# A change to a kernel

A Trainium2 kernel in raw Bass. Each change is traced through the code before it is run; then its result is given, and at the end why.

## The inputs

From the reference program:

~~~python
D_MODEL = 1024
BATCH = 1
SEQ = 512
DEPTH = 2
GRID_W = 64
CTX_LEN = 256
D_MIX = D_MODEL
D_FOURIER = D_MIX // 2
FOURIER_GROUPS = 8
FOURIER_GW = D_FOURIER // FOURIER_GROUPS
D_MLSTM = D_MIX - D_FOURIER
MLSTM_HEADS = 4
MLSTM_HD = D_MLSTM // MLSTM_HEADS
N_GATE = 4 * MLSTM_HEADS
D_IN = D_FOURIER + 2 * D_MLSTM + N_GATE
CONV_K = 3
CHUNK = 128
D_FF = 2816
N_MOD = 9
FFN_RES = 0.5
EPS = 1e-6
kernel_name = "hybrid_fourier_mlstm_macaron_dit"
_drawn_inputs = setup_inputs
def setup_inputs(seed: int = 0) -> dict:
    key = jax.random.key(seed)
    ks = jax.random.split(key, 20)
    nrm = lambda k, shape, s: jax.random.normal(k, shape, jnp.float32) * s
    forget_bias = jnp.linspace(3.0, 6.0, MLSTM_HEADS, dtype=jnp.float32)
    gb = nrm(ks[14], (DEPTH, 4, MLSTM_HEADS), 0.1)
    gb = gb + jnp.stack([jnp.zeros_like(forget_bias), forget_bias,
                         jnp.zeros_like(forget_bias), forget_bias])[None]
    return {
        "x": nrm(ks[0], (BATCH, SEQ, D_MODEL), 1.0),
        "c": nrm(ks[1], (BATCH, D_MODEL), 1.0),
        "ctx": nrm(ks[2], (BATCH, CTX_LEN, D_MODEL), 1.0),
        "c_ctx": nrm(ks[3], (D_MODEL,), 1.0),
        "w_ada": nrm(ks[4], (DEPTH, D_MODEL, N_MOD * D_MODEL), 0.5 * D_MODEL ** -0.5),
        "b_ada": nrm(ks[5], (DEPTH, N_MOD * D_MODEL), 0.02),
        "norm_w": 1.0 + nrm(ks[6], (DEPTH, 6, D_MODEL), 0.05),
        "w_ff_in": nrm(ks[7], (DEPTH, 2, D_MODEL, 2 * D_FF), D_MODEL ** -0.5),
        "w_ff_out": nrm(ks[8], (DEPTH, 2, D_FF, D_MODEL), D_FF ** -0.5),
        "w_in": nrm(ks[9], (DEPTH, D_MODEL, D_IN), D_MODEL ** -0.5),
        "w_fmix": nrm(ks[10], (DEPTH, FOURIER_GROUPS, FOURIER_GW, FOURIER_GW), FOURIER_GW ** -0.5),
        "conv_w": nrm(ks[11], (DEPTH, CONV_K, CONV_K, D_MLSTM), (CONV_K * CONV_K) ** -0.5),
        "conv_b": nrm(ks[12], (DEPTH, D_MLSTM), 0.02),
        "w_qkv": nrm(ks[13], (DEPTH, 3, MLSTM_HEADS, MLSTM_HD, MLSTM_HD), MLSTM_HD ** -0.5),
        "gate_b": gb,
        "mlstm_norm_w": 1.0 + nrm(ks[15], (DEPTH, D_MLSTM), 0.05),
        "w_out": nrm(ks[16], (DEPTH, D_MIX, D_MODEL), D_MIX ** -0.5),
    }
def setup_inputs(seed=0):
    import zlib
    import numpy as np
    out = dict(_drawn_inputs(seed))
    spreads = {}
    factors = {'conv_b': 3.072, 'mlstm_norm_w': 4.469}
    for name, (base, spread) in spreads.items():
        noise = np.random.default_rng([zlib.crc32(name.encode()), seed]).standard_normal(out[name].shape)
        drawn = base * np.exp(spread * noise) if base else spread * noise
        out[name] = __import__('jax').numpy.asarray(drawn.astype(out[name].dtype))
    for name, factor in factors.items():
        out[name] = (out[name] * factor).astype(out[name].dtype)
    return out
~~~

## The kernel

This version passes the check below. Parts that the changes do not touch are left out, as marked.

~~~python
from contextlib import ExitStack, contextmanager
import numpy as np
import concourse.bass as bass
from concourse import mybir
F32 = mybir.dt.float32
F32R = mybir.dt.float32r
BF16 = mybir.dt.bfloat16
ALU = mybir.AluOpType
ACT = mybir.ActivationFunctionType
AX_X = mybir.AxisListType.X
P = 128
D = 1024
KC = D // P
# ... lines 14 to 20 left out
GW = 384
GT = GW // P
SLOT = 2048
HB = 512
# ... lines 25 to 29 left out
HG = FC * GW
A_H = XN
A_YS = A_H + 8 * GW
# ... lines 33 to 38 left out
A_CONV = A_H + HG + 8 * GW
# ... lines 40 to 113 left out
def build(nc, x_in, w_ada0, w_ada_t, c_row_in, norm_w, w_ff_in, w_ff_out, w_in, w_gates, w_out, w_qkv, cvec_in, gate_b_in,
          b_col_in, nw_col_in, convw_in, convb_in, hn_w_in, fmix_in, dft_l_in, dft_c_in, dft_g_in, tri_in, out):
    ctx = ExitStack()
    with ctx:
# ... lines 118 to 125 left out
        hj_hi = [sb(f"hj_hi{i}", [P, GW], F32R) for i in range(4)]
        hj_lo = [sb(f"hj_lo{i}", [P, GW], F32R) for i in range(4)]
# ... lines 128 to 130 left out
        acc = sb("acc", [P, 2, HB])
# ... lines 132 to 135 left out
        ident = sb("ident", [P, P])
# ... lines 137 to 144 left out
        m_scale = sb("m_scale", [P, KC, 2])
        m_shift = sb("m_shift", [P, KC, 2])
# ... lines 147 to 152 left out
        ps = ctx.enter_context(nc.psum_tensor("ps", [P, 8, 512], F32))
# ... lines 154 to 173 left out
        def in_parts(sub, groups):
            if not sub["final"]:
                return [(2 * g, 0, g * GW, GW) for g in groups]
# ... lines 177 to 179 left out
        def gate_out(sub, f, part):
            b, col, _, wd = part
# ... lines 182 to 195 left out
        xab = at(A_XAB, NT * P).rearrange("p (t n) -> p t n", t=NT)
        place = {"gate": A_GATE, "head": A_HEAD}
        def small(n, which="gate", end=A_DFTG):
            place[which] += n
            assert place[which] <= end
            return at(place[which] - n, n)
        ab = at(A_GATE, 256)
        g16 = small(NT * 16)
        g_abs = small(48).rearrange("p (a h) -> p a h", h=4)
        lfs = small(64).rearrange("p (d k h) -> p d k h", d=2, k=8)
        igs = small(64).rearrange("p (d k h) -> p d k h", d=2, k=8)
        b_tok = small(64)
        r_tok = small(64)
        r_row = small(P)
        cm_row = small(P)
        m_row = small(P)
        nm_row = small(P)
        d_row = small(P)
        rw_row = small(P)
        p0 = small(6 * 64)
        rmax0, btot0, m0, mprev0, mlast0, dec0 = (p0[0:1, 64 * i:64 * i + 64] for i in range(6))
        cols = small(4)
        dec = small(64)
        em_arg = small(64)
        wi, em, wst = (small(48).rearrange("p (d t h) -> p d t h", d=2, t=NT) for _ in range(3))
        def head(n):
            return small(n, "head", XN)
        qT, kT = head(TOK), head(TOK)
        ktok = head(TOK).rearrange("p (t n) -> p t n", t=NT)
        vtok = head(NT * HV).rearrange("p (t n) -> p t n", t=NT)
        wv = head(NT * HV).rearrange("p (t n) -> p t n", t=NT)
        wt = head(TOK).rearrange("p (t n) -> p t n", t=NT)
        cst = head(NT * HV).rearrange("p (k n) -> p k n", k=NT)
        num = wv
        bn = small(NT * 6).rearrange("p (t n) -> p t n", t=NT)
        mv = small(NT * 2).rearrange("p (t n) -> p t n", t=NT)
        den = small(4 * NT).rearrange("p (a t) -> p a t", a=4)
        def hsum(h):
# ... lines 234 to 240 stand in the diff
            "y_sq y_done std1 x_new std2 rs2 xs xT modded xn_hi xn_done "
            "gated gate_in dft_in rows_sb rows_mm out_dma dve act_ms act_ms2 "
            "win_evac mix_const g_cp g_tok g_abs g_exp g_ln g_lf g_b g_r g_rT g_rmx g_rr g_m g_dec g_bc g_rows g_T g_arg g_w "
            "ab_mm ab_sb fold folded xab_mm xab_sb f_mm f_sb conv conv_silu "
            "qkv_mm qkv_sb st_mm mb_mm wt_sb wv_sb cloc_mm cst_sb p_sb io_mm comb hvar hstd hn hnT mix_done"
        ).split():
            S[name] = ctx.enter_context(nc.semaphore("s_" + name))
        S["ada_first"] = [ctx.enter_context(nc.semaphore(f"s_ada_first{i}")) for i in range(4)]
        S["ada0_raw"] = [ctx.enter_context(nc.semaphore(f"s_ada0_raw{i}")) for i in range(8)]
        N_SLOTS = SUBS[-1]["slot"] + SUBS[-1]["in_slots"] + SUBS[-1]["k_slots"]
        block = ctx.enter_context(nc.Block())
        def in_steps(sub, loop, per):
            n0 = sub["slot"]
            done = LEAD
            for l, h0, count in sub["ada_in"]:
                with loop(count, per[0]) as i:
                    for s in range(2):
                        yield (i * 2 + (done + s), i * 2 + (n0 + done + s), i * 2 + (done + s), s, (l, i, h0, l * HALVES + h0),
                               (0, 1))
                done += 2 * count
            if done < FC:
                with loop((FC - done) // 2, per[1]) as i:
                    for s in range(2):
                        yield i * 2 + (done + s), i * 2 + (n0 + done + s), i * 2 + (done + s), s, None, (0, 1)
            for k in range(FC, FC + LEAD):
                half = None
                if sub["ada_tail"]:
                    l, h0 = sub["ada_tail"]
                    half = (l, 0, h0, l * HALVES + h0)
                yield k, n0 + k, k - FC, k % 2, half, (1,)
        def out_steps(sub, g, loop, per):
            k = sub["k_slots"]
            n0 = sub["slot"] + sub["in_slots"] + g * k
            s = 0
            if g == 0:
                if sub["ada_out"]:
                    l, h = sub["ada_out"]
                    for i in range(2):
                        for u in range(4):
                            yield i * 4 + u, n0 + i * 4 + u, i * 4 + u, (l, h + i, l * HALVES + h + i), u, None
                    s = 8
                else:
                    for s in range(2):
                        yield s, n0 + s, s, None, None, None
                    s = 2
            while g == 1 and s < min(norm_stages(sub, 0), k):
                yield s, n0 + s, s, None, None, s
                s += 1
            pairs = (k - 1 - s) // 2
            if pairs > 1:
                with loop(pairs, per) as i:
                    for u in range(2):
                        yield i * 2 + (s + u), i * 2 + (n0 + s + u), s + u, None, None, None
                s += 2 * pairs
            while s < k:
                yield s, n0 + s, s, None, None, None
                s += 1
        def psum_tile(i):
            return ps[:, 2 * i:2 * i + 2, :].rearrange("p b n -> p (b n)")
        def norm_work(sub, g, s):
            n = sub["groups"][g]
            a, b, t, c = s, s - 1, s - 2, s - 3
            lo = c if g == 0 else s - 4
            if sub["kind"] == "ffn" and g == 0 and not sub["final"]:
                t = t // 2 if t % 2 == 0 else -1
                c = lo = c // 2 if c % 2 == 0 else -1
            if sub["kind"] == "mix" and g == 0:
                b, t, c, lo = s, s - 1, s - 1, s - 1
            if sub["final"]:
                b = t = c = lo = -1
            return [i if 0 <= i < n else None for i in (a, b, t, c, lo)]
        def norm_stages(sub, g):
            if sub["kind"] == "ffn" and g == 0 and not sub["final"]:
                return 2 * sub["groups"][g] + 2
            if sub["kind"] == "mix" and g == 0:
                return sub["groups"][g] + 1
# ... lines 317 to 322 stand in the diff
            m, n0 = sub["mix"], sub["slot"]
            outs = tiles_of(sub)
            n_out = sum(sub["groups"])
            ctx_out = n_out == NT
            def evac(ch):
                n = n0 + ch // 2 + (1 if ch >= 4 else 0)
                act.wait_ge(S["w_used"], 2 * n + ch % 2 + 1 + START)
                for g in range(2):
                    w = GW if ch < 4 else sub["groups"][g] * P
                    dst = xmT[:, ch, g * GW:g * GW + w] if ch < 4 else mixT[:, g, ch - 4, 0:w]
                    b = ch % 3
                    src = ps[:, b + 3 * g, 0:w] if ch < 4 or ctx_out else ps[:, b, g * GW:g * GW + w]
                    ins = nc.scalar.activation(dst, src, ACT.Sigmoid if ch >= 8 else ACT.Copy)
                ins.then_inc(S["win_evac"], 1)
            def conv_silu(h):
                act.wait_ge(S["conv"], 4 * m + h + 1)
                nc.scalar.activation(convT[:, h, :], convT[:, h, :], ACT.Silu).then_inc(S["conv_silu"], 1)
            def split(s):
                split_w(n0 + s, (n0 + s) % 2, KC * 16 if s == 2 else SLOT)
            evac(0)
            evac(1)
            split(2)
            evac(2)
            evac(3)
            split(3)
            conv_silu(0)
            split(4)
            evac(4)
            act.wait_ge(S["g_abs"], m + 1)
            nc.scalar.activation(g_abs, g_abs, ACT.Exp, scale=-1.0).then_inc(S["g_exp"], 1)
            act.wait_ge(S["g_exp"], m + 1)
            nc.scalar.activation(g_abs, g_abs, ACT.Ln, bias=ones[:, 0:1]).then_inc(S["g_ln"], 1)
            conv_silu(1)
            evac(5)
            split(5)
            evac(6)
            conv_silu(2)
            evac(7)
            split(6)
# ... lines 362 to 379 left out
            def take(dst, src, scale, signal):
                nc.scalar.activation(dst, src, ACT.Copy, scale=scale).then_inc(S[signal], 1)
            def project(h, a):
                dst, b0 = ((qT, 0), (kT, 2), (ktok, 4), (vtok, 0))[a]
                act.wait_ge(S["qkv_mm"], 4 * (4 * m + h) + a + 1)
                for g in range(2):
                    w = (len(outs[g]) if a == 0 else GT) * P
                    src = ps[:, b0 + g, 0:w]
                    if a < 2:
                        to = dst[:, g * GW:g * GW + w]
# ... lines 390 to 392 left out
                    ins = nc.scalar.activation(to, src, ACT.Copy, scale=float(HD) ** -0.5 if a in (1, 2) else 1.0)
                ins.then_inc(S["qkv_sb"], 1)
            def weights(h, d):
# ... lines 396 to 399 left out
                for t in outs[0] + outs[1]:
                    col = scan_col(d, scan_k(d, t), h)
                    ins = nc.scalar.activation(wt[:, t, :], ps[:, 2 + t // GT, (t % GT) * P:(t % GT + 1) * P], ACT.Exp,
                                               bias=r_tok[:, col:col + 1])
                ins.then_inc(S["wt_sb"], 1)
            for h in range(HEADS):
# ... lines 406 to 418 left out
                nc.scalar.activation(mixT[:, 0, h, :], ps[:, 7, 0:GW], ACT.Copy)
                ins = nc.scalar.activation(mixT[:, 1, h, 0:P], ps[:, 7, GW:512], ACT.Copy)
                if ctx_out:
                    ins = nc.scalar.activation(mixT[:, 1, h, P:GW], ps[:, 6, 0:CTX], ACT.Copy)
# ... lines 423 to 426 left out
                nc.scalar.activation(den[:, 0, 0:n_out], mv[:, 0:n_out, 1], ACT.Sqrt, bias=eps[:, 0:1]).then_inc(S["hstd"], 1)
        def mixer_dve(dve, own, sub, split_w, first_out):
# ... lines 429 to 431 left out
            link = own.link
            g5 = g16.rearrange("p (t d b h) -> p t d b h", t=NT, d=2, b=2)
            v8 = lambda a: a.rearrange("p (d c) -> p d c", d=2)
            def split(s):
                split_w(n0 + s, (n0 + s) % 2, KC * 16 if s == 2 else SLOT)
# ... lines 437 to 455 left out
            def gates_copy():
                dve.wait_ge(S["w_used"], 2 * (n0 + 3) + START)
                nc.vector.tensor_copy(acc[0:16, :, 0:GW], ps[0:16, 6:8, 0:GW]).then_inc(S["g_cp"], 1)
# ... lines 459 to 557 left out
            def combine(h, d):
                md = 2 * (4 * m + h) + d
                dve.wait_ge(S["io_mm"], md + 1)
                for g in range(2):
# ... lines 562 to 567 left out
                    if g == 0:
                        own.mark(ins)
# ... lines 570 to 612 left out
        def head_out(pe, sub, h):
# ... lines 614 to 617 left out
            for t in range(n_out):
                ins = nc.tensor.transpose(ps[:, 6 + t // GT, (t % GT) * P:(t % GT + 1) * P], hsum(h)[:, t, :], ident[:])
            ins.then_inc(S["hnT"], 1)
        def mixer_pe(pe, sub, turn_late, banks_free):
# ... lines 622 to 626 left out
            def chunk(ch, groups):
# ... lines 628 to 634 left out
                for k in range(KC):
                    for i, (w, xx) in enumerate(((hi, xn_hi), (hi, xn_lo), (lo, xn_hi))):
                        for g in groups:
                            wd = GW if ch < 4 or ctx_out else SEQ
                            ins = mm(ps[:, ch % 3 + 3 * g, 0:wd], w[:, k, c * P:(c + 1) * P], xx[:, k, g * GW:g * GW + wd],
# ... lines 640 to 658 left out
            for k in range(KC):
                for i, (xx, w) in enumerate(((xn_hi, hi), (xn_lo, hi), (xn_hi, lo))):
                    for g in range(2):
                        ins = mm(ps[0:16, 6 + g, 0:GW], w[:, k, :], xx[:, k, g * GW:(g + 1) * GW],
# ... lines 663 to 666 left out
            for t in range(NT):
                ins = nc.tensor.transpose(ps[:, 7, t * 16:t * 16 + 16], acc[0:16, t // GT, (t % GT) * P:(t % GT + 1) * P], ident[0:16, 0:16])
# ... lines 669 to 677 left out
            nc.tensor.transpose(ps[0:64, 7, 224:352], r_tok, ident[:]).then_inc(S["g_rT"], 1)
            chunk(7, out_groups)
            pe.wait_ge(S["g_rmx"], m + 1)
            mm(ps[0:1, 7, 352:416], cols[0:64, 2:3], ident[0:64, 0:64], start=True, stop=True).then_inc(S["g_rr"], 1)
# ... lines 682 to 688 left out
            for i, row in enumerate((m_row, d_row, rw_row)):
                ins = nc.tensor.transpose(ps[:, 7, 64 * i:64 * i + 64], row[0:64], ident[0:64, 0:64])
# ... lines 691 to 693 left out
            def project(h, a):
                for g in range(2):
                    if a < 2:
                        w = (len(outs[g]) if a == 0 else GT) * P
                        ins = mm(ps[:, 2 * a + g, 0:w], qkv_w[:, a, h, :], convT[:, h, g * GW:g * GW + w], start=True, stop=True)
# ... lines 699 to 704 left out
            def maxima(h, d):
                for g in range(2):
                    nt = len(outs[g])
                    mm(ps[:, 2 + g, 0:nt * P], ident_bf[:], mask[:, d, :].unsqueeze(1).to_broadcast([P, nt, P]), start=True, stop=False)
                    for i, t in enumerate(outs[g]):
                        col = scan_col(d, scan_k(d, t), h)
                        ins = mm(ps[:, 2 + g, i * P:(i + 1) * P], ident[0:64, col:col + 1].to_broadcast([64, P]), nm_row[0:64],
# ... lines 712 to 787 left out
        def _(sp):
# ... lines 789 to 794 left out
            def unit(count, l, h, u):
                sp.wait_ge(S["ada_used"], 2 * count + START)
                src = w_ada_t[l].rearrange("(h u) p k -> u p h k", u=4)[u, :, bass.ds(h, 1), :].rearrange("p h k -> p (h k)")
                sp.dma_start(acc[:].rearrange("p a n -> p (a n)"), src).then_inc(S["ada_raw"], 16)
# ... lines 799 to 804 left out
            def load_x(tiles, name):
                for t in tiles:
                    sp.dma_start(x[:, t, :], x_in[t]).then_inc(S[name], 16)
            sp.dma_start(cvec[:], cvec_in).then_inc(S["c_in"], 16)
            first_half(0)
            for dst, src in ((b_col[:], b_col_in), (nw_col[:], nw_col_in)):
                sp.dma_start(dst, src).then_inc(S["early_consts"], 16)
# ... lines 812 to 814 left out
            load_x(range(GT), "x_in")
            first_units(3, range(4))
            load(0, 0, w_ff_in[0, 0, 0])
            load_x(range(GT, NT), "x_late")
            load(1, 1, w_ff_in[0, 0, 1])
            for dst, src in ((convw[:], convw_in), (convb[:], convb_in), (hn_w[:], hn_w_in), (tri, tri_in), (gate_b[:], gate_b_in)):
                sp.dma_start(dst, src).then_inc(S["consts"], 16)
# ... lines 822 to 867 left out
        def _(pool):
            nc.gpsimd.memset(ones[:], 1.0)
            nc.gpsimd.memset(eps[:], EPS)
            nc.gpsimd.memset(ident[:], 0.0).then_inc(S["pool_consts"], 1)
            pool.wait_ge(S["pool_consts"], 1)
            nc.gpsimd.affine_select(out=ident[:], in_=ident[:], compare_op=ALU.not_equal, fill=1.0, base=0,
                                    pattern=[[-1, P]], channel_multiplier=1).then_inc(S["pool_consts"], 1)
            steps = Count(pool, S["fold"])
            def fold(sub, h):
# ... lines 877 to 883 left out
                steps.mark(nc.gpsimd.tensor_tensor(fold_tmp[:, P:n - 1], low[:, P + 1:n], low[:, GW - 1:n:-1], ALU.add))
                steps.wait()
                nc.gpsimd.tensor_tensor(lat, low[:, P:0:-1], lat, ALU.subtract)
                steps.mark(nc.gpsimd.tensor_tensor(low[:, n + 1:GW], low[:, n - 1:P:-1], low[:, n + 1:GW], ALU.subtract))
                steps.wait()
                ins = nc.gpsimd.tensor_copy(low[:, 1:n], fold_tmp[:, 0:n - 1])
                if sum(sub["groups"]) == NT:
                    cx, c2 = mixT[:, 1, h, P:GW], fold_tmp[:, n:n + P - 1]
# ... lines 892 to 898 left out
                pool.sem_inc(S["folded"], 1)
            pool.wait_ge(S["x_in"], 16 * GT)
            pool.wait_ge(S["x_late"], 16 * (NT - GT))
# ... lines 902 to 910 left out
        def _(act):
            loop = plain_loop(act)
            def split_w(n, par, width=SLOT):
                if isinstance(n, int) and n >= N_SLOTS:
                    return
                act.wait_ge(S[f"w_raw{par}"], n * 8 + (16 - 8 * par))
                if not isinstance(n, int) or n >= 2:
                    act.wait_ge(S["w_used"], n * 2 - 2 + START)
                nc.scalar.activation(w_hi[par][:, 0:width], raw[par][:, 0:width], ACT.Copy).then_inc(S["w_hi"], 1)
# ... lines 920 to 930 left out
            def stage(sub, g, s):
# ... lines 932 to 935 left out
                if c is not None:
                    prenorm_split(x0 + c, tiles[c], turn_bank(sub["next"], c) if g else 6)
# ... lines 938 to 943 left out
            def prenorm_stat(xi, t, i):
                nc.scalar.activation(dummy, x[:, t, :], ACT.Square, scale=1.0 / 32,
                                     accum_out=stat[:, i, 3:4]).then_inc(S["act_ms2"], 1)
                act.wait_ge(S["act_ms2"], xi + 1)
                nc.scalar.activation(stat[:, i, 4:5], stat[:, i, 3:4], ACT.Sqrt, bias=eps[:, 0:1]).then_inc(S["std2"], 1)
            def prenorm_scale(xi, t, i):
                act.wait_ge(S["rs2"], xi + 1)
                nc.scalar.activation(ys(i), x[:, t, :], ACT.Copy, scale=stat[:, i, 5:6]).then_inc(S["xs"], 1)
            def prenorm_split(xi, t, b):
                act.wait_ge(S["modded"], xi + 1)
                nc.scalar.activation(xn_hi[:, :, t * P:(t + 1) * P], ps[:, b:b + 2, :].rearrange("p b (c w) -> p (b c) w", w=P),
                                     ACT.Copy).then_inc(S["xn_hi"], 1)
            def mean_square(yi, i, src):
                nc.scalar.activation(dummy, src, ACT.Square, scale=1.0 / 32, accum_out=stat[:, i, 0:1]).then_inc(S["y_sq"], 1)
                act.wait_ge(S["y_sq"], yi + 1)
                nc.scalar.activation(stat[:, i, 1:2], stat[:, i, 0:1], ACT.Sqrt, bias=eps[:, 0:1]).then_inc(S["std1"], 1)
            def evacuate(sub, g):
                n_end = sub["slot"] + sub["in_slots"] + (g + 1) * sub["k_slots"]
                for i in range(sub["groups"][g]):
                    if i < sub["groups"][g] - 1:
                        act.wait_ge(S["y_done"], sub["y_done"] + g * (GT - 1) + i + 1)
                    else:
                        act.wait_ge(S["w_used"], 2 * n_end + START)
                    mean_square(sub["y"] + g * GT + i, i, psum_tile(i))
            def load_constants(sub):
                l, j = sub["l"], sub["j"]
                if sub["y"]:
                    act.wait_ge(S["x_new"], sub["y"])
                nw = norm_w[l, 2 * j + 1:2 * j + 2, :]
                for s in range(2):
                    act.dma_start(gate_row[:, s, :], nw.to_broadcast([P, D])).then_inc(S["gate_in"], 16)
                if sub["kind"] == "mix":
                    act.wait_ge(S["xn_done"], sub["xn"])
                    act.dma_start(qkv_w, w_qkv[l].rearrange("a h d e -> d a h e")).then_inc(S["mix_const"], 16)
                    for dst, src in ((fmix_w, fmix_in[l]), (dft_g, dft_g_in), (tri, tri_in)):
                        act.dma_start(dst, src).then_inc(S["mix_const"], 16)
            def first_out(sub):
                nb = sub["slot"] + sub["in_slots"]
                for c in range(2):
                    hj(sub, 0, c, 2 * nb + c, nb % 2 * 2 + c)
            act.dma_start(silu_row[:], c_row_in.to_broadcast([P, 2, D])).then_inc(S["c_row"], 16)
            act.wait_ge(S["c_in"], 16)
            nc.scalar.activation(silu_c[:], cvec[:], ACT.Silu).then_inc(S["silu_c"], 1)
            act.wait_ge(S["c_row"], 16)
            nc.scalar.activation(silu_row[:], silu_row[:], ACT.Silu).then_inc(S["silu_row"], 1)
            act.wait_ge(S["pool_consts"], 2)
            for t in range(GT):
                act.wait_ge(S["x_in"], 16 * GT)
                prenorm_stat(t, t, t)
# ... lines 993 to 1003 stand in the diff
                act.wait_ge(S["w_used"], n * 2 + 2 + START)
                for part in in_parts(sub, groups):
                    b, col, _, wd = part
                    ins = nc.scalar.activation(gate_out(sub, f, part), ps[:, s * 4 + b, col:col + wd], ACT.Silu)
                ins.then_inc(S["silu"], 1)
            def lead(prev, sub):
                n0, late = sub["slot"], sub["late"]
                par0, x0 = n0 % 2, sub["xn"] - late
                tiles = tiles_of(prev)[1] if prev else list(range(GT, NT))
                def stat_(i):
                    if prev and i < late:
                        act.wait_ge(S["x_new"], sub["y"] - late + i + 1)
                        prenorm_stat(x0 + i, tiles[i], i)
                def scale_(i):
                    if prev and i < late:
                        prenorm_scale(x0 + i, tiles[i], i)
                def split_(i):
                    if i < late:
                        prenorm_split(x0 + i, tiles[i], turn_bank((sub["l"], sub["j"]), i))
                if prev:
                    evacuate(prev, 1)
                split_w(n0 + 1, 1 - par0)
                stat_(0)
                stat_(1)
                scale_(0)
                scale_(1)
                gate_silu(sub, 0, n0, 0, 0, (0,))
                stat_(2)
                scale_(2)
                load_constants(sub)
                split_w(n0 + 2, par0)
                split_(0)
                split_(1)
                gate_silu(sub, 1, n0 + 1, 1, 1, (0,))
                split_w(n0 + 3, 1 - par0)
                split_(2)
                gate_silu(sub, 2, n0 + 2, 2, 0, (0,))
                split_w(n0 + 4, par0)
                gate_silu(sub, 3, n0 + 3, 3, 1, (0,))
            prev = None
            for sub in SUBS:
                l, j, n0 = sub["l"], sub["j"], sub["slot"]
                par0 = n0 % 2
                if sub["kind"] == "ffn":
                    lead(prev, sub)
                    for k, n, f, s, half, groups in in_steps(sub, loop, (0, 0)):
                        split_w(n + 1, (par0 + s + 1) % 2)
# ... lines 1051 to 1053 left out
                else:
                    load_constants(sub)
                    mixer_act(act, sub, split_w, first_out)
                for g in range(len(sub["groups"])):
# ... lines 1058 to 1065 left out
                    for s, n, par, half, u, st in out_steps(sub, g, loop, 0):
# ... lines 1067 to 1070 left out
                        split_w(n + 1, ahead)
# ... lines 1072 to 1083 left out
                if sub["next"][1] == 1:
                    evacuate(sub, 1)
                    split_w(n0 + sub["in_slots"] + 2 * sub["k_slots"] + 1, (par0 + sub["in_slots"] + 1) % 2)
# ... lines 1087 to 1089 left out
        def _(dve):
            own = Count(dve, S["dve"])
            dve.sem_inc(S["w_lo"], START)
            dve.sem_inc(S["ada_used"], START)
            def split_w(n, par, width=SLOT):
                if isinstance(n, int) and n >= N_SLOTS:
                    return
                dve.wait_ge(S["w_hi"], n + 1)
                if not isinstance(n, int) or n >= 2:
                    dve.wait_ge(S["w_used"], n * 2 - 2 + START)
                nc.vector.tensor_tensor(w_lo[par][:, 0:width], raw[par][:, 0:width], w_hi[par][:, 0:width].bitcast(F32),
                                        ALU.subtract).then_inc(S["w_lo"], 1)
# ... lines 1102 to 1107 left out
            def unit(half, count, u, n_streams):
                if u == 0:
                    dve.wait_ge(S["fin_read"], half)
                dve.wait_ge(S["ada_raw"], count * 16 + 16)
                for s in range(n_streams):
                    dve.wait_ge(S["ada_used"], count * 2 + (s + START))
                    ins = nc.vector.scalar_tensor_tensor(out=junk[:], in0=acc[:].rearrange("p a n -> p (a n)"), scalar=1.0,
# ... lines 1115 to 1117 left out
            def add_bias(h, hl, src):
                bias = b_col[:, bass.ds(h * 4, 4)].unsqueeze(2).to_broadcast([P, 4, 2])
                dst = vecs[:, bass.ds(hl, 1), :, :].rearrange("p a c s -> p (a c) s")
                nc.vector.tensor_tensor(dst, src, bias, ALU.add).then_inc(S["fin_read"], 1)
# ... lines 1122 to 1124 left out
            def finish_col(h, hl, bank_):
                dve.wait_ge(S["fin_mm"], h + 1)
                add_bias(h, hl, ps[:, bank_, GW:GW + 8].rearrange("p (c s) -> p c s", s=2))
# ... lines 1128 to 1135 left out
            def make_mod(l, j):
                h = 6 * j
                dve.wait_ge(S["fin_read"], l * HALVES + h + 4)
                nc.vector.tensor_copy(m_shift[:], vecs[:, h:h + 2].rearrange("p a c s -> p (a c) s"))
                own.link(nc.vector.scalar_tensor_tensor(
                    out=m_scale[:], in0=vecs[:, h + 2:h + 4].rearrange("p a c s -> p (a c) s"), scalar=1.0,
# ... lines 1142 to 1145 left out
            def prenorm_mod(xi, t, b):
                s = 0 if t < NTL else 1
                tile = ps[:, b:b + 2, :].rearrange("p b (c w) -> p (b c) w", w=P)
                dve.wait_ge(S["xT"], xi + 1)
                own.link(nc.vector.tensor_tensor(tile, tile, m_scale[:, :, s].unsqueeze(2).to_broadcast([P, KC, P]), ALU.mult))
                nc.vector.tensor_tensor(tile, tile, m_shift[:, :, s].unsqueeze(2).to_broadcast([P, KC, P]),
                                        ALU.add).then_inc(S["modded"], 1)
            def prenorm_lo(xi, t, b):
                tile = ps[:, b:b + 2, :].rearrange("p b (c w) -> p (b c) w", w=P)
                dve.wait_ge(S["xn_hi"], xi + 1)
                nc.vector.tensor_tensor(xn_lo[:, :, t * P:(t + 1) * P], tile, xn_hi[:, :, t * P:(t + 1) * P].bitcast(F32),
                                        ALU.subtract).then_inc(S["xn_done"], 1)
            def residual(sub, g, i):
                dve.wait_ge(S["std1"], sub["y"] + g * GT + i + 1)
                own.link(nc.vector.reciprocal(stat[:, i, 2:3], stat[:, i, 1:2]))
                nc.vector.scalar_tensor_tensor(out=ys(i), in0=psum_tile(i), scalar=stat[:, i, 2:3],
                                               in1=gate_row[:, 0 if tiles_of(sub)[g][i] < NTL else 1, :],
                                               op0=ALU.mult, op1=ALU.mult).then_inc(S["gated"], 1)
            def stage(sub, g, s):
                tiles, y0, x0 = tiles_of(sub)[g], sub["y"] + g * GT, sub["xn"] + g * GT
                a, b, _, c, lo = norm_work(sub, g, s)
                if c is not None and b == a:
                    prenorm_mod(x0 + c, tiles[c], turn_bank(sub["next"], c) if g else 6)
                if b is not None:
                    prenorm_rs(x0 + b, b)
                if c is not None and b != a:
                    prenorm_mod(x0 + c, tiles[c], turn_bank(sub["next"], c) if g else 6)
                if lo is not None:
                    prenorm_lo(x0 + lo, tiles[lo], turn_bank(sub["next"], lo) if g else 6)
            def evacuate(sub, g):
                if sub["y"] + g * GT:
                    dve.wait_ge(S["x_new"], sub["y"] + g * GT)
                for i in range(sub["groups"][g]):
                    residual(sub, g, i)
            def first_out(sub):
                nb = sub["slot"] + sub["in_slots"]
                for c in range(2):
                    hj(sub, 0, c, sub["hj"] + c, 2 * nb + c, nb % 2 * 2 + c)
            def first_units(i, units):
                for u in units:
                    dve.wait_ge(S["ada0_raw"][4 * (i - 2) + u], 16)
                    for s in range(2):
                        done = 8 * (i - 2) + 2 * u + s
                        if done:
                            dve.wait_ge(S["ada0_used"], done)
                        nc.vector.scalar_tensor_tensor(out=junk[:], in0=ada0_t(i)[:, u, :], scalar=1.0, in1=silu_row[:, s, :], op0=ALU.mult,
                                                       op1=ALU.mult, accum_out=ada_col[:, u, s:s + 1]).then_inc(S["ada0_used"], 1)
            def first_rows(i):
                dve.wait_ge(S["rows_mm"], i + 1)
                nc.vector.tensor_copy(acc[0:2, i % 2, :], ps[0:2, 5 - i, :]).then_inc(S["rows_sb"], 1)
            dve.wait_ge(S["silu_row"], 1)
            first_units(2, range(2))
# ... lines 1198 to 1222 stand in the diff
            dve.wait_ge(S["pool_consts"], 2)
            nc.vector.tensor_copy(ident_bf[:], ident[:])
            nc.vector.tensor_scalar(mask[:], tri, -1.0, -NEG, ALU.add, ALU.mult).then_inc(S["dve_consts"], 1)
            def gate_mul(sub, k, f, s, groups):
                dve.wait_ge(S["silu"], k + (sub["proj"] + 1))
                for part in in_parts(sub, groups):
                    b, col, _, wd = part
                    hd = gate_out(sub, f, part)
                    ins = nc.vector.tensor_tensor(hd, hd, ps[:, s * 4 + b + 1, col:col + wd], ALU.mult)
                ins.then_inc(S["h_done"], 1)
            def lead(prev, sub):
                n0, late = sub["slot"], sub["late"]
                par0, x0 = n0 % 2, sub["xn"] - late
                tiles = tiles_of(prev)[1] if prev else list(range(GT, NT))
                def rs_(i):
                    if prev and i < late:
                        prenorm_rs(x0 + i, i)
                def mod_(i):
                    if i < late:
                        prenorm_mod(x0 + i, tiles[i], turn_bank((sub["l"], sub["j"]), i))
                def lo_(i):
                    if i < late:
                        prenorm_lo(x0 + i, tiles[i], turn_bank((sub["l"], sub["j"]), i))
                if prev:
                    evacuate(prev, 1)
                split_w(n0 + 1, 1 - par0)
                rs_(0)
                rs_(1)
                mod_(0)
                rs_(2)
                mod_(1)
                gate_mul(sub, 0, 0, 0, (0,))
                split_w(n0 + 2, par0)
                lo_(0)
                lo_(1)
                gate_mul(sub, 1, 1, 1, (0,))
                mod_(2)
                split_w(n0 + 3, 1 - par0)
                lo_(2)
                gate_mul(sub, 2, 2, 0, (0,))
                split_w(n0 + 4, par0)
                gate_mul(sub, 3, 3, 1, (0,))
            prev = None
            for sub in SUBS:
                l, j, n0 = sub["l"], sub["j"], sub["slot"]
                par0 = n0 % 2
                if sub["kind"] == "ffn":
# ... lines 1270 to 1273 left out
                    for k, n, f, s, half, groups in in_steps(sub, own.loop, (0, 0)):
                        split_w(n + 1, (par0 + s + 1) % 2)
# ... lines 1276 to 1285 left out
                else:
                    mixer_dve(dve, own, sub, split_w, first_out)
                if sub["next"]:
                    make_mod(*sub["next"])
                for g in range(len(sub["groups"])):
# ... lines 1291 to 1299 left out
                    for s, n, par, half, u, st in out_steps(sub, g, own.loop, 0):
# ... lines 1301 to 1304 left out
                        split_w(n + 1, ahead)
# ... lines 1306 to 1323 left out
                if sub["next"][1] == 1:
                    evacuate(sub, 1)
                    split_w(n0 + sub["in_slots"] + 2 * sub["k_slots"] + 1, (par0 + sub["in_slots"] + 1) % 2)
# ... lines 1327 to 1329 left out
        def _(pe):
            loop = plain_loop(pe)
            mm = nc.tensor.matmul
            pe.sem_inc(S["w_used"], START)
            def project_in(sub, n, par, b, groups=(0, 1)):
# ... lines 1335 to 1337 left out
                for c in range(2):
                    for k in range(KC):
                        for i, (w, xx) in enumerate(((hi, xn_hi), (hi, xn_lo), (lo, xn_hi))):
                            for part, col, t0, wd in in_parts(sub, groups):
                                ins = mm(ps[:, 4 * b + part + c, col:col + wd], w[:, k, c, :], xx[:, k, t0:t0 + wd],
                                         start=(k == 0 and i == 0), stop=(k == KC - 1 and i == 2))
                ins.then_inc(S["w_used"], 2)
            def project_out(sub, g, s, n, par, q0, first, last):
# ... lines 1346 to 1348 left out
                pe.wait_ge(S["w_lo"], n + 1 + START)
                def part(i, c):
                    for a, (xx, w) in enumerate(((halves[c][0], hi), (halves[c][0], lo), (halves[c][1], hi))):
                        for hf in range(2):
                            ins = mm(ps[:, 2 * i + hf, :], xx[:, i * P:(i + 1) * P], w[:, c, hf * 512:(hf + 1) * 512],
                                     start=first and c == 0 and a == 0, stop=last and c == 1 and a == 2,
                                     skip_group_check=True)
                    return ins
                n_tiles = sub["groups"][g]
                if last or (first and g == 1):
                    pe.wait_ge(S["hj_lo"], s * 2 + (q0 + 2))
                    for i in range(n_tiles):
                        if g == 1 and first:
                            pe.wait_ge(S["gated"], sub["y"] + i + 1)
                        for c in range(2):
                            ins = part(i, c)
                            if i == n_tiles - 1:
                                ins.then_inc(S["w_used"], 1)
                        if last and i < n_tiles - 1:
                            ins.then_inc(S["y_done"], 1)
                    return
                for c in range(2):
                    pe.wait_ge(S["hj_lo"], s * 2 + (q0 + c + 1))
                    for i in range(n_tiles):
                        ins = part(i, c)
                    ins.then_inc(S["w_used"], 1)
            def gate_half(sub, i, b0):
                h = 6 * sub["j"] + 4 + i
                pe.wait_ge(S["fin_read"], sub["l"] * HALVES + h + 1)
                if sub["gate"] or i:
                    pe.wait_ge(S["row_read"], 2 * sub["gate"] + (i if b0 == 6 and not sub["final"] else 0))
                for s in range(2):
                    for c in range(4):
                        ins = mm(ps[:, b0 + s, c * P:(c + 1) * P], vecs[:, h, c, s:s + 1].to_broadcast([P, P]), ident[:],
                                 start=True, stop=True)
                ins.then_inc(S["row_mm"], 1)
            def turn(xi, i, rows, b=6, before=0):
                pe.wait_ge(S["xs"], xi + 1)
                if xi > before:
# ... lines 1388 to 1395 stand in the diff
            pe.wait_ge(S["pool_consts"], 2)
            pe.wait_ge(S["silu_c"], 1)
            for i in range(2):
                pe.wait_ge(S["ada_first"][i], 16)
                for k in range(KC):
                    ins = mm(ps[0:2, 5 - i, :], silu_c[:, k, :], ada0(i)[:, k, :], start=(k == 0), stop=(k == KC - 1))
                ins.then_inc(S["rows_mm"], 1)
            for i in range(2):
                pe.wait_ge(S["rows_sb"], i + 1)
# ... lines 1405 to 1411 stand in the diff
                     turn_bank((sub["l"], sub["j"]), i), min(i, 1))
            def banks_free(sub, k):
                if sub["y"]:
                    pe.wait_ge(S["gated"], sub["y"] - sub["late"] + min(k, sub["late"]))
            def lead(sub):
                n0, late, p0 = sub["slot"], sub["late"], sub["proj"]
                par0 = n0 % 2
                pe.wait_ge(S["xn_done"], sub["xn"] - late)
                banks_free(sub, 1)
                project_in(sub, n0, par0, 0, (0,))
                turn_late(sub, 0)
                if late > 1:
                    banks_free(sub, 2)
                    turn_late(sub, 1)
                banks_free(sub, late)
                project_in(sub, n0 + 1, 1 - par0, 1, (0,))
                if late > 2:
                    turn_late(sub, 2)
                pe.wait_ge(S["h_done"], p0 + 1)
                project_in(sub, n0 + 2, par0, 0, (0,))
                pe.wait_ge(S["h_done"], p0 + 2)
# ... lines 1433 to 1439 stand in the diff
                if sub["kind"] == "ffn":
                    lead(sub)
                    if sub["final"]:
                        gate_half(sub, 0, 2)
                        gate_half(sub, 1, 6)
                    for k, n, f, s, half, groups in in_steps(sub, loop, (0, 0)):
                        pe.wait_ge(S["h_done"], k + (sub["proj"] - 1))
                        project_in(sub, n, (par0 + s) % 2, s, groups)
                    pe.wait_ge(S["h_done"], sub["proj"] + sub["in_slots"] - (0 if sub["final"] else 1))
                else:
                    mixer_pe(pe, sub, turn_late, banks_free)
                for g in range(len(sub["groups"])):
                    nb = n0 + sub["in_slots"] + g * sub["k_slots"]
                    q0 = sub["hj"] + g * 2 * sub["k_slots"]
                    pb = nb % 2
                    done = 0
                    for s, n, par, half, u, st in out_steps(sub, g, loop, 0):
                        dyn = not isinstance(s, int)
                        project_out(sub, g, s, n, (pb + par) % 2, q0,
                                    first=(not dyn and s == 0), last=(not dyn and s == sub["k_slots"] - 1))
                        if sub["kind"] == "mix" and g == 0 and s == 0:
                            head_out(pe, sub, HEADS - 1)
                            pe.wait_ge(S["mix_done"], HEADS * (sub["mix"] + 1))
                        if not sub["final"] and g == 0 and not dyn and s < 2:
                            if sub["kind"] == "ffn":
                                pe.wait_ge(S["h_done"], sub["proj"] + sub["in_slots"])
                            gate_half(sub, s, 6)
                        if st is not None and not sub["final"]:
                            t = norm_work(sub, 0, st)[2]
                            if t is not None:
                                turn(sub["xn"] + t, t, 2 * sub["gate"] + 2)
                            done = st + 1
                for s in range(done, norm_stages(sub, 0)):
                    t = norm_work(sub, 0, s)[2]
                    if t is not None:
                        turn(sub["xn"] + t, t, 2 * sub["gate"] + 2)
def kernel(x, c, ctx, c_ctx, w_ada, b_ada, norm_w, w_ff_in, w_ff_out, w_in, w_fmix, conv_w, conv_b, w_qkv, gate_b,
           mlstm_norm_w, w_out):
    import concourse.bacc as bacc
# ... lines 1479 to 1497 left out
    arrays = {
        "x_in": np.concatenate([np.asarray(x)[0], np.asarray(ctx)[0]]).reshape(NT, P, D),
# ... lines 1500 to 1530 left out
~~~

## The check

Each version is built for the chip and then run in the instruction-level simulator with its race detector on. The run must end, and the outputs must be finite and agree with the reference within bounds. A version can fail by a data race, a semaphore race, a deadlock, NaN or inf, wrong values, a read of memory that it has not written, or a refusal by the build. The simulator fills memory that was never written with NaN and refuses most reads of bytes that still belong to an earlier tile.

## Change 1, to the kernel above

~~~diff
--- before.py
+++ after.py
@@ -234,7 +234,7 @@
             return convT[:, h, :].rearrange("p (t n) -> p t n", t=NT)
         S = {}
         for name in (
-            "c_in x_late early_consts consts pool_consts ada0_used dve_consts x_in "
+            "c_in x_late mod_made early_consts consts pool_consts ada0_used dve_consts x_in "
             "w_raw0 w_raw1 w_hi w_lo w_used "
             "ada_raw ada_used c_row silu_row fin_mm fin_read row_mm row_read silu_c "
             "silu h_done hj_hi hj_lo "
@@ -317,6 +317,8 @@
             return sub["groups"][g] + 3 + g
         def turn_bank(nxt, i):
             return 6 if i % 2 == 0 else 4 if nxt[1] == 1 else 2
+        def first_bank(i):
+            return (6, 2, 4)[i]
         def plain_loop(eng):
             return lambda trips, per: eng.Fori(0, trips)
         def mixer_act(act, sub, split_w, first_out):
@@ -993,11 +995,17 @@
             for t in range(GT):
                 prenorm_scale(t, t, t)
             split_w(0, 0)
+            act.wait_ge(S["mod_made"], 1)
+            act.wait_ge(S["xT"], GT)
+            for k in range(KC):
+                part = ps[:, first_bank(2) + k // 4, (k % 4) * P:(k % 4 + 1) * P]
+                ins = nc.scalar.activation(part, part, ACT.Identity, scale=m_scale[:, k, 0:1], bias=m_shift[:, k, 0:1])
+            prenorm_split(0, 0, first_bank(0))
+            prenorm_split(1, 1, first_bank(1))
+            prenorm_split(2, 2, first_bank(2))
             act.wait_ge(S["x_late"], 16 * (NT - GT))
             for t in range(GT, NT):
                 prenorm_stat(t, t, t)
-            for t in range(GT):
-                prenorm_split(t, t, turn_bank((0, 0), t))
             for t in range(GT, NT):
                 prenorm_scale(t, t, t)
             def gate_silu(sub, k, n, f, s, groups):
@@ -1198,25 +1206,25 @@
             first_rows(0)
             first_units(2, range(2, 4))
             dve.wait_ge(S["early_consts"], 16 * 2)
-            finish_col(0, 0, 6)
+            finish_col(0, 0, 0)
             dve.wait_ge(S["ada0_used"], 8)
             add_bias(2, 2, ada_col[:])
             dve.wait_ge(S["fin_read"], 2)
             first_rows(1)
-            finish_col(1, 1, 6)
+            finish_col(1, 1, 0)
             for t in range(GT):
                 prenorm_rs(t, t)
             first_units(3, range(4))
             dve.wait_ge(S["ada0_used"], 16)
             add_bias(3, 3, ada_col[:])
             make_mod(0, 0)
-            for i in range(GT + 1):
-                if i < GT:
-                    prenorm_mod(i, i, turn_bank((0, 0), i))
-                if i == 1:
-                    split_w(0, 0)
-                if i > 0:
-                    prenorm_lo(i - 1, i - 1, turn_bank((0, 0), i - 1))
+            dve.wait_ge(S["dve"], own.n)
+            dve.sem_inc(S["mod_made"], 1)
+            for i in range(2):
+                prenorm_mod(i, i, first_bank(i))
+            split_w(0, 0)
+            for i in range(GT):
+                prenorm_lo(i, i, first_bank(i))
             for t in range(GT, NT):
                 prenorm_rs(t, t)
             dve.wait_ge(S["consts"], 16 * 5)
@@ -1388,8 +1396,6 @@
                     pe.wait_ge(S["xn_done"], xi - before)
                 if rows:
                     pe.wait_ge(S["row_read"], rows)
-                else:
-                    pe.wait_ge(S["fin_read"], 4)
                 for c in range(KC):
                     ins = nc.tensor.transpose(ps[:, b + c // 4, (c % 4) * P:(c % 4 + 1) * P], ys(i)[:, c * P:(c + 1) * P], ident[:])
                 ins.then_inc(S["xT"], 1)
@@ -1405,7 +1411,7 @@
                 if i:
                     pe.wait_ge(S["fin_read"], 1)
                 for c in range(4):
-                    ins = nc.tensor.transpose(ps[:, 6, GW + 2 * c:GW + 2 * c + 2], acc[0:2, i % 2, c * P:(c + 1) * P], ident[0:2, 0:2])
+                    ins = nc.tensor.transpose(ps[:, 0, GW + 2 * c:GW + 2 * c + 2], acc[0:2, i % 2, c * P:(c + 1) * P], ident[0:2, 0:2])
                 ins.then_inc(S["fin_mm"], 1)
             def turn_late(sub, i):
                 turn(sub["xn"] - sub["late"] + i, i if sub["y"] else GT + i, 2 * sub["gate"],
@@ -1433,7 +1439,7 @@
                 project_in(sub, n0 + 3, 1 - par0, 1, (0,))
                 pe.wait_ge(S["xn_done"], sub["xn"])
             for t in range(GT):
-                turn(t, t, 0, turn_bank((0, 0), t), min(t, 1))
+                turn(t, t, 0, first_bank(t), t)
             for sub in SUBS:
                 n0 = sub["slot"]
                 par0 = n0 % 2
~~~

### Trace

1. Hunks in order.
   - Names: `mod_made` joins the semaphore list.
   - `first_bank(i)` is added and returns 6, 2, 4.
   - ACT prologue: new waits on `mod_made` 1 and `xT` GT (3). Eight `Identity` activations run in place over banks 4 and 5, reading `m_scale` and `m_shift`. Three `prenorm_split` calls move ahead of the `x_late` wait and use banks 6, 2, 4.
   - DVE prologue: `finish_col` reads bank 0 instead of 6. `mod_made` is incremented after `make_mod(0, 0)`. `prenorm_mod` runs for tiles 0 and 1 only, then `split_w(0, 0)`, then `prenorm_lo` for tiles 0, 1, 2.
   - PE `turn`: the `fin_read` 4 wait of the `rows == 0` case is removed.
   - PE small transposes: bank 6 becomes bank 0, columns 384 to 391.
   - PE first turns: `first_bank(t)`, with `before` equal to t.

2. New semaphore. The string is split and each name gets `nc.semaphore`, so `mod_made` exists. The printed list holds somewhat over a hundred names plus 12 indexed ones. The Trainium skill's overview gives 256 per NeuronCore, of which some are reserved, and one more fits.

3. Bank 0 for the small transposes. Can the second overwrite the first before it is read? With i = 1, PE waits `fin_read` 1, which `add_bias` posts on the instruction that reads bank 0. The next user of banks 0 and 1 is `project_in(sub, n0, par0, 0, (0,))`, behind `pe.wait_ge(S["xn_done"], sub["xn"] - late)`. `xn_done` comes from DVE `prenorm_lo`, issued after `make_mod`, which waits `fin_read` 4. Bank 0 is ordered.

4. Removed `fin_read` 4 wait. What did it guard?
   - Turn 0 writes banks 6 and 7; with the small transposes gone, nothing printed before it uses them.
   - Turn 1 writes banks 2 and 3, with no earlier printed user.
   - Turn 2 writes banks 4 and 5, where the row matmuls put `ps[0:2, 5 - i, :]`, that is bank 5 then bank 4. DVE `first_rows(i)` reads them and posts `rows_sb`. PE waits `rows_sb` 1 and then 2 in the preceding loop, so both reads have completed.
   - Each turn waits `xs` t + 1 for `ys(t)`. `if xi > before` is false for t = 0, 1, 2, and no bank is reused among the three.
   - `turn_late` in the first lead follows the `xn_done` wait, which implies `fin_read` 4.
   The removal exposes no unordered access in the printed lines.

5. `mod_made`. DVE copies `m_shift`, then links the `m_scale` instruction, then executes `dve.wait_ge(S["dve"], own.n)` and `dve.sem_inc(S["mod_made"], 1)`. The Trainium skill's PSUM page warns that a sequencer increment does not signal completion of earlier engine work. Here the increment sits behind a wait on an engine-posted count, so it does not outrun the linked instruction. The body of `Count` and the tail of `make_mod` are left out; what is printed shows a link on the `m_scale` write. Its posting follows the earlier `m_shift` copy on a strict FIFO engine. ACT waits `mod_made` 1, which has one increment.

6. ACT Identity operands. `part` is [128, 128] fp32 in PSUM, for k = 0 at bank 4 column 0, k = 3 at bank 4 column 384, and k = 7 at bank 5 column 384. Scale and bias are [128, 1] SBUF columns, legal for an ACTIVATE. ACT may read and write PSUM in fp32. The values give scale * x + shift, as the two DVE operations did. `xT` 3 means the third turn has landed. DVE works on banks 6, 7, 2, 3 meanwhile, so no bank conflict arises.

7. Who announces that tile 2 is modulated? The loop assigns `ins = nc.scalar.activation(...)` eight times, and the next line is `prenorm_split(0, 0, first_bank(0))`. No `ins.then_inc` follows. `prenorm_split` begins with `act.wait_ge(S["modded"], xi + 1)`. Its demands are:
   - split 0 needs `modded` 1;
   - split 1 needs `modded` 2;
   - split 2 needs `modded` 3.
   The printed increments of `modded` come from DVE `prenorm_mod`, one per call. The new loop is `for i in range(2)`, so tiles 0 and 1 give 1 and 2. Can a third arrive by another path?

8. Run DVE by hand. `prenorm_mod(0)` waits `xT` 1 and posts `modded` 1; `prenorm_mod(1)` waits `xT` 2 and posts `modded` 2. `split_w(0, 0)` waits `w_hi` 1, which ACT posted before its new waits. `prenorm_lo(0)` needs `xn_hi` 1, given by split 0. `prenorm_lo(1)` needs `xn_hi` 2, given by split 1. `prenorm_lo(2)` needs `xn_hi` 3, and that increment belongs to ACT split 2. The next `prenorm_mod` is `mod_(0)` in DVE `lead`, later in program order than `prenorm_lo(2)`, so DVE cannot reach it.

9. Run ACT by hand. Splits 0 and 1 pass and leave `xn_hi` at 2. Split 2 waits `modded` 3 while the semaphore stands at 2. DVE waits `xn_hi` 3. PE finishes its three turns, enters `lead` and waits `xn_done` 3, with only 2 posted by `prenorm_lo(0)` and `prenorm_lo(1)`. The three engines stand still on every schedule.

10. Could something fail before that stop? The `Identity` writes and split 2's read are same-engine accesses with no completion wait of their own, but split 2 is never issued. The earlier accesses in banks 0 and 2 to 7 were ordered in steps 3, 4 and 6. `modded` has one incrementing engine in the printed code, so no ambiguous wait precedes the stop.

11. Weighing. The bank moves and the removed wait hold together. The handover of tile 2's modulation from DVE to ACT drops its `modded` increment, while both the split and the subtraction still count three tiles. The expected first failure is a hang in the prologue, with ACT at `modded` 3, DVE at `xn_hi` 3 and PE at `xn_done` 3. It does not depend on timing.

Verdict before the run: it deadlocks (chance of passing: 2 in 100).

### Result

The version deadlocked.

~~~text
DeadlockException: Deadlock detected!
simulate(): machine quiescent with 33 timeline(s) still parked — deadlock:
  core 0 I-1020: parked on SemWait { wait: SyncWait { sync_type: semaphore, id: 135, ant_name: Some("s_modded"), wait_mode: sem_ge_imm, wait_value: Some(3), wait_reg: None }, receive_overhead_ns: 8 }
  core 0 I-3347: parked on SemWait { wait: SyncWait { sync_type: semaphore, id: 136, ant_name: Some("s_xn_hi"), wait_mode: sem_ge_imm, wait_value: Some(3), wait_reg: None }, receive_overhead_ns: 7 }
[cut]
~~~

## Trying a fix

Steps 7 to 9 found it: I-1020 waits `s_modded` 3, I-3347 `s_xn_hi` 3; the rest is cut. Tile 2 needs its `modded` increment after the `Identity` writes complete and after split 1's wait. Posting directly on `ins` could satisfy split 0 early; `mod_made` 2 carries the completion.

~~~diff
--- before.py
+++ after.py
@@ -1001,6 +1001,9 @@
                 part = ps[:, first_bank(2) + k // 4, (k % 4) * P:(k % 4 + 1) * P]
                 ins = nc.scalar.activation(part, part, ACT.Identity, scale=m_scale[:, k, 0:1], bias=m_shift[:, k, 0:1])
+            ins.then_inc(S["mod_made"], 1)
             prenorm_split(0, 0, first_bank(0))
             prenorm_split(1, 1, first_bank(1))
+            act.wait_ge(S["mod_made"], 2)
+            act.sem_inc(S["modded"], 1)
             prenorm_split(2, 2, first_bank(2))
             act.wait_ge(S["x_late"], 16 * (NT - GT))
~~~

ACT posts `modded` 3 only after split 1's wait for 2, so neither earlier split can count it. The wait for `mod_made` 2 completes the `Identity` writes first. DVE posts `modded` 4 only after `xn_hi` 3, so the totals agree. The new risks are a second engine incrementing `modded` and the prologue beyond the old stop, including left-out lines; both look ordered in the printed code, so a pass is likely. Chance of passing: 86 in 100.

The patched version passed the check.

The run confirms that tile 2's missing increment was the fault and that the handover through `mod_made` passes in the simulator; the patched version was not run on a chip. The patch cures the fault and keeps the whole change, the early `Identity` work included. The loop could instead stand after split 1 and post `modded` itself, which would give up its place ahead of splits 0 and 1. No hunk was tested alone.

## Why change 1 failed

The deciding rule comes from the code: a `wait_ge` never passes when the reachable increments add up to less than the value it waits for. A chip would hang too (not run); the Trainium skill on debugging hangs lists an unsatisfiable semaphore wait as a cause. Before the change, the Vector engine's loop over `range(GT + 1)` called `prenorm_mod` under `if i < GT`, once for each tile that was split, and each call posted its own increment on its final write.

The trace in hindsight. The forecast of the trace was right. Step 7 decided it by finding no `then_inc` after the eight activations and counting two `modded` increments; steps 8 and 9 closed the cycle. The Tensor engine's wait for `xn_done` 3 follows from the code but is not in the printed part of the message.

Step 2 is false: "somewhat over a hundred names plus 12 indexed ones". The printed string holds 93 names, `mod_made` included, so 105 semaphores with the 12 indexed ones, still below the 256 on the core, of which some are reserved.

Step 5 rested on the left-out `Count` body and the end of `make_mod`. The patched version keeps the bank moves, the removed `fin_read` wait and the `mod_made` handover from the Vector engine, and it passes, which settles those doubts for the simulator only.

To carry over. When one iteration of a counted producer loop moves to another engine, recount the semaphore posts against every consumer's wait value. Check that the moved work posts its increment after completion, and that for each wait that does not count it the increment is ordered after that wait or after the increments that the wait counts.
